# A change to a kernel

A Trainium2 kernel in Tile for eight cores. Each change is traced through the code before it is run; then its result is given, and at the end why.

## The inputs

From the reference program:

~~~python
D_MODEL = 1024
BATCH = 1
SEQ = 512
DEPTH = 2
N_MIXERS = 2
CHUNK = 128
GMLP_WIDTH = 2 * D_MODEL
GMLP_GROUPS = 8
GMLP_GROUP_DIM = GMLP_WIDTH // GMLP_GROUPS
FOX_HEAD_DIM = 64
FOX_HEADS = D_MODEL // FOX_HEAD_DIM
FOX_WIDTH = FOX_HEADS * FOX_HEAD_DIM
Q_BLOCK = 128
D_FF = 4 * D_MODEL
N_GMLP = (DEPTH + 1) // 2
N_FOX = DEPTH // 2
RMS_EPS = 1e-6
LN_EPS = 1e-5
kernel_name = "hybrid_gmlp_fox_sqrelu_trunk"
_drawn_inputs = setup_float32
def setup_float32(seed: int = 0) -> dict:
    key = jax.random.key(0)
    ks = jax.random.split(key, 20)
    f32 = jnp.float32
    D, E, G, W, H, Dh = D_MODEL, GMLP_WIDTH, GMLP_GROUPS, FOX_WIDTH, FOX_HEADS, FOX_HEAD_DIM
    nrm = lambda k, shape, s: jax.random.normal(k, shape, f32) * s
    x = nrm(ks[0], (BATCH, SEQ, D), 1.0)
    gmlp_w_in = nrm(ks[1], (N_GMLP, D, 2 * E), D ** -0.5)
    gmlp_ln_g = 1.0 + nrm(ks[2], (N_GMLP, E), 0.02)
    gmlp_ln_b = nrm(ks[3], (N_GMLP, E), 0.02)
    gmlp_w_s = nrm(ks[4], (N_GMLP, G, CHUNK, CHUNK), CHUNK ** -0.5)
    gmlp_b_s = 1.0 + nrm(ks[5], (N_GMLP, G, CHUNK), 0.1)
    gmlp_w_out = nrm(ks[6], (N_GMLP, E, D), E ** -0.5)
    fox_w_in = nrm(ks[7], (N_FOX, D, 4 * W + H), D ** -0.5)
    fox_b_f = jnp.linspace(0.0, 4.0, H, dtype=f32)[None, :] + nrm(ks[8], (N_FOX, H), 0.1)
    fox_q_g = 1.0 + nrm(ks[9], (N_FOX, Dh), 0.02)
    fox_k_g = 1.0 + nrm(ks[10], (N_FOX, Dh), 0.02)
    fox_w_out = nrm(ks[11], (N_FOX, W, D), W ** -0.5)
    mix_norm_g = 1.0 + nrm(ks[12], (DEPTH, D), 0.02)
    mlp_norm_g = 1.0 + nrm(ks[13], (DEPTH, D), 0.02)
    mlp_w1 = nrm(ks[14], (DEPTH, D, D_FF), D ** -0.5)
    mlp_w2 = nrm(ks[15], (DEPTH, D_FF, D), D_FF ** -0.5)
    return {"x": x, "gmlp_w_in": gmlp_w_in, "gmlp_ln_g": gmlp_ln_g, "gmlp_ln_b": gmlp_ln_b,
            "gmlp_w_s": gmlp_w_s, "gmlp_b_s": gmlp_b_s, "gmlp_w_out": gmlp_w_out,
            "fox_w_in": fox_w_in, "fox_b_f": fox_b_f, "fox_q_g": fox_q_g, "fox_k_g": fox_k_g,
            "fox_w_out": fox_w_out, "mix_norm_g": mix_norm_g, "mlp_norm_g": mlp_norm_g,
            "mlp_w1": mlp_w1, "mlp_w2": mlp_w2}
def setup_float32(seed=0):
    import zlib
    import numpy as np
    out = dict(_drawn_inputs(seed))
    spreads = {}
    factors = {'gmlp_ln_g': 6.803,
     'gmlp_ln_b': 7.147,
     'fox_q_g': 8.0,
     'fox_k_g': 8.0,
     'mix_norm_g': 3.215}
    for name, (base, spread) in spreads.items():
        noise = np.random.default_rng([zlib.crc32(name.encode()), seed]).standard_normal(out[name].shape)
        drawn = base * np.exp(spread * noise) if base else spread * noise
        out[name] = __import__('jax').numpy.asarray(drawn.astype(out[name].dtype))
    for name, factor in factors.items():
        out[name] = (out[name] * factor).astype(out[name].dtype)
    return out
def setup_inputs():
    return {k: jnp.asarray(v).astype(jnp.bfloat16) for k, v in setup_float32(0).items()}
~~~

## The kernel

This version passes the check below. Lines that stand in the diff are not repeated here, as marked.

~~~python
from concourse import bass, mybir
BF = mybir.dt.bfloat16
F32 = mybir.dt.float32
ALU = mybir.AluOpType
ACTF = mybir.ActivationFunctionType
# ... lines 6 to 11 stand in the diff
        "gmlp_ln_g": (None, ALL8),
        "gmlp_ln_b": (None, ALL8),
        "gmlp_w_s": (None, ALL8, None, None),
        "gmlp_b_s": (None, ALL8, None),
        "gmlp_w_out": (None, ALL8, None),
        "fox_b_f": (None, ALL8),
        "fox_w_out": (None, ALL8, None),
# ... lines 19 to 24 stand in the diff
    out = outs[0]
    with (
        tc.sbuf_pool(name="w", bufs=1) as wp,
        tc.sbuf_pool(name="rx", bufs=1) as rp,
        tc.sbuf_pool(name="act", bufs=2) as ap_,
        tc.psum_pool(name="pa", bufs=4) as pa,
        tc.psum_pool(name="pb", bufs=4) as pb,
    ):
        uid = [0]
        def one(shape, dt, name):
            return wp.tile(shape, dt, name=name)
        def psa(shape, dt=F32):
            uid[0] += 1
            return pa.tile(shape, dt, name=f"pa{uid[0]}", tag="a")
        def psb(shape, dt=F32):
            uid[0] += 1
            return pb.tile(shape, dt, name=f"pb{uid[0]}", tag="b")
        def tmp(shape, dt, tag, bufs=2):
            uid[0] += 1
            return ap_.tile(shape, dt, name=f"{tag}{uid[0]}", tag=tag, bufs=bufs)
# ... lines 45 to 122 stand in the diff
        V.tensor_copy(cols[:, 0:16], ct[:])
        gmix0 = cols[:, 0:8]
        gmix1 = cols[:, 8:16]
        gmlp0 = cols[:, 16:24]
        gmlp1 = cols[:, 24:32]
        qg, kg, bs = cols[:, 32:33], cols[:, 33:34], cols[:, 34:35]
        def bc(ap2, shape):
# ... lines 130 to 352 stand in the diff
                    mm(sc[:, n - 128 : n], ident[:], cmask[:], start=False, stop=True)
# ... lines 354 to 416 stand in the diff
~~~

## The check

Each version is built for the chip and then run in the instruction-level simulator with its race detector on. The run must end, and the outputs must be finite and agree with the reference within bounds. A version can fail by a data race, a semaphore race, a deadlock, NaN or inf, wrong values, a read of memory that it has not written, or a refusal by the build. The simulator fills memory that was never written with NaN and refuses most reads of bytes that still belong to an earlier tile. Tile gives a tile its slot at its first write; tiles of one tag take their slots in the order in which the code first writes them, while other ready work may be reordered; a deadlock over slots is found when the kernel is built.

## Change 1, to the kernel above

~~~diff
--- before.py
+++ after.py
@@ -6,6 +6,7 @@
 AX = mybir.AxisListType
 GROUPS = [list(range(8))]
 NCH = 4
+I32 = mybir.dt.int32
 ALL8 = ("core_a", "core_b", "hbm")
 def input_shard_spec():
     return {
@@ -19,6 +20,15 @@
         "mlp_w1": (None, None, ALL8),
         "mlp_w2": (None, ALL8, None),
     }
+ORDER = (
+    "G1a.0 G1a.1 G1b.0 G1b.1 G1a.2 G1a.3 G1b.2 G2a.0 G1b.3 G2b.0 G2a.1 G2c.0 G2b.1 G2c.1 G2a.2 G2b.2 R0.0 "
+    "G2c.2 R0.1 G2a.3 S0.0 G2b.3 S0.1 M1.0 G2c.3 R0.2 M1.1 M2.0 R0.3 M1.2 M2.1 R1.0 S0.2 M1.3 S1.0 M2.2 "
+    "R1.1 S0.3 S1.1 M2.3 F1.0 R1.2 F1.1 S1.2 R1.3 F2.0 S1.3 F3.0 F2.1 F1.2 F4.0 F1.3 F3.1 F5.0 F2.2 F6.0 "
+    "F7.0 F4.1 F3.2 F2.3 F5.1 F6.1 R2.0 F7.1 F4.2 F3.3 S2.0 F5.2 F6.2 F7.2 R2.1 F4.3 S2.1 F5.3 N1.0 F6.3 "
+    "R2.2 F7.3 N1.1 S2.2 N2.0 R2.3 N2.1 S2.3 N1.2 R3.0 R3.1 N1.3 N2.2 N2.3 OUT.0 OUT.1 R3.2 R3.3 OUT.2 "
+    "OUT.3 "
+)
+PACE = {"G1b": 2, "G2c": 3, "M1": 4, "M2": 3, "F1": 3, "F7": 3}
 def kernel(tc, ins, outs):
     nc = tc.nc
     V, S, G, PE, SY = nc.vector, nc.scalar, nc.gpsimd, nc.tensor, nc.sync
@@ -45,78 +55,87 @@
         mm = PE.matmul
         sp_pid = SY.partition_id()
         dv_pid = V.partition_id()
+        SYNC = mybir.DependencyInfo(mybir.DependencyClass.Sync, mybir.DependencyReason.DATA)
         xt = [one([128, 1024], BF, f"xt{c}") for c in range(NCH)]
         rows = one([128, 128], BF, "rows")
-        SY.dma_start(out=xt[0][:], in_=ins["x"][0, 0:128, :])
         gin = one([128, 8, 512], BF, "gin")
         gin_src = ins["gmlp_w_in"][0].rearrange("(k p) f -> p k f", p=128)
+        SY.dma_start(out=xt[0][:], in_=ins["x"][0, 0:128, :])
         SY.dma_start(out=rows[0:16, :], in_=ins["mix_norm_g"].rearrange("i (k p) -> (i k) p", p=128))
-        SY.dma_start(out=gin[:, :, 256:512], in_=gin_src[:, :, bass.ds(sp_pid * 256 + 2048, 256)])
-        SY.dma_start(out=gin[:, :, 0:256], in_=gin_src[:, :, bass.ds(sp_pid * 256, 256)])
-        for c in range(1, NCH):
-            SY.dma_start(out=xt[c][:], in_=ins["x"][0, 128 * c : 128 * c + 128, :])
-        SY.dma_start(out=rows[16:32, :], in_=ins["mlp_norm_g"].rearrange("i (k p) -> (i k) p", p=128))
-        for h in range(2):
-            SY.dma_start(out=rows[32:33, 64 * h : 64 * h + 64], in_=ins["fox_q_g"][0:1, :])
-            SY.dma_start(out=rows[33:34, 64 * h : 64 * h + 64], in_=ins["fox_k_g"][0:1, :])
-        SY.dma_start(out=rows[34:35, :], in_=ins["gmlp_b_s"][0])
+        for q in range(2):
+            ks = slice(4 * q, 4 * q + 4)
+            for j in (1, 0):
+                SY.dma_start(out=gin[:, ks, 256 * j : 256 * j + 256], in_=gin_src[:, ks, bass.ds(sp_pid * 256 + 2048 * j, 256)])
+            SY.dma_start(out=xt[1 + q][:], in_=ins["x"][0, 128 * q + 128 : 128 * q + 256, :])
+        SY.dma_start(out=xt[3][:], in_=ins["x"][0, 384:512, :])
         ws_raw = one([128, 128], BF, "ws_raw")
         SY.dma_start(out=ws_raw[:], in_=ins["gmlp_w_s"][0, 0])
         lng = one([128, 256], BF, "lng")
         lnb = one([128, 256], BF, "lnb")
         SY.dma_start(out=lng[:], in_=ins["gmlp_ln_g"][0].partition_broadcast(128))
         SY.dma_start(out=lnb[:], in_=ins["gmlp_ln_b"][0].partition_broadcast(128))
+        SY.dma_start(out=rows[34:35, :], in_=ins["gmlp_b_s"][0])
+        SY.dma_start(out=rows[16:32, :], in_=ins["mlp_norm_g"].rearrange("i (k p) -> (i k) p", p=128))
+        SY.dma_start(out=rows[32:33, 0:64], in_=ins["fox_q_g"][0:1, :])
+        SY.dma_start(out=rows[33:34, 0:64], in_=ins["fox_k_g"][0:1, :])
+        gout = one([128, 2, 1024], BF, "gout")
+        gout_src = ins["gmlp_w_out"][0].rearrange("(k p) f -> p k f", p=128)
+        w1 = [one([128, 8, 512], BF, f"w1_{i}") for i in range(2)]
+        w2 = [one([128, 4, 1024], BF, f"w2_{i}") for i in range(2)]
+        fw = one([128, 8, 512], BF, "fw")
+        ff = one([128, 8, 2], BF, "ff")
+        fout = one([128, 1024], BF, "fout")
         bf_bc = one([128, 2], BF, "bf_bc")
-        SY.dma_start(out=bf_bc[:], in_=ins["fox_b_f"][0].partition_broadcast(128))
-        gout = one([128, 2, 1024], BF, "gout")
-        SY.dma_start(out=gout[:], in_=ins["gmlp_w_out"][0].rearrange("(k p) f -> p k f", p=128))
-        w1, w2 = [], []
+        fsrc = ins["fox_w_in"][0].rearrange("(k p) f -> p k f", p=128)
+        late = []
+        def later(o, i):
+            late.append((o, i))
+        for q in range(2):
+            later(gout[:, q], gout_src[:, q])
         def load_mlp(i):
-            a = one([128, 8, 512], BF, f"w1_{i}")
-            b = one([128, 4, 1024], BF, f"w2_{i}")
             sa = ins["mlp_w1"][i].rearrange("(k p) f -> p k f", p=128)
             sb = ins["mlp_w2"][i].rearrange("(k p) f -> p k f", p=128)
-            for q in range(2):
-                SY.dma_start(out=a[:, 4 * q : 4 * q + 4, :], in_=sa[:, 4 * q : 4 * q + 4, :])
-            for q in range(2):
-                SY.dma_start(out=b[:, 2 * q : 2 * q + 2, :], in_=sb[:, 2 * q : 2 * q + 2, :])
-            w1.append(a)
-            w2.append(b)
+            for q in range(4):
+                later(w1[i][:, 2 * q : 2 * q + 2, :], sa[:, 2 * q : 2 * q + 2, :])
+            for q in range(4):
+                later(w2[i][:, q], sb[:, q])
         load_mlp(0)
-        fw = one([128, 8, 4, 128], BF, "fw")
-        ff = one([128, 8, 2], BF, "ff")
-        fsrc = ins["fox_w_in"][0].rearrange("(k p) f -> p k f", p=128)
+        later(bf_bc[:], ins["fox_b_f"][0].partition_broadcast(128))
         for j in range(4):
-            SY.dma_start(out=fw[:, :, j, :], in_=fsrc[:, :, bass.ds(sp_pid * 128 + 1024 * j, 128)])
-        SY.dma_start(out=ff[:], in_=fsrc[:, :, bass.ds(sp_pid * 2 + 4096, 2)])
-        fout = one([128, 1024], BF, "fout")
-        SY.dma_start(out=fout[:], in_=ins["fox_w_out"][0])
+            later(fw[:, :, 128 * j : 128 * j + 128], fsrc[:, :, bass.ds(sp_pid * 128 + 1024 * j, 128)])
+        later(ff[:], fsrc[:, :, bass.ds(sp_pid * 2 + 4096, 2)])
+        later(fout[:], ins["fox_w_out"][0])
         load_mlp(1)
+        def load(n, gate):
+            for _ in range(n):
+                if late:
+                    o, i = late.pop(0)
+                    d = SY.dma_start(out=o, in_=i)
+                    if gate is not None:
+                        tc.add_manual_dep(d.ins, gate.ins.name, SYNC, reason="pace the weight loads")
+        warm = one([128, 2], F32, "warm")
+        V.memset(warm[:], 0.0)
+        S.activation(warm[:, 1:2], warm[:, 0:1], ACTF.Gelu_apprx_tanh)
         ident = one([128, 128], BF, "ident")
+        identf = one([128, 128], F32, "identf")
         ones = one([128, 128], BF, "ones")
-        bones = one([128, 128], BF, "bones")
-        tri = one([128, 128], BF, "tri")
+        trif = one([128, 128], F32, "trif")
         cmask = one([128, 128], BF, "cmask")
-        mhalf = one([128, 1], F32, "mhalf")
-        eps6 = one([128, 1], F32, "eps6")
         G.memset(ident[:], 0.0)
         G.affine_select(out=ident[:], in_=ident[:], pattern=[[-1, 128]], compare_op=ALU.not_equal, fill=1.0, base=0, channel_multiplier=1)
-        G.memset(mhalf[:], -0.5)
-        V.memset(eps6[:], 1e-6)
         V.memset(ones[:], 1.0)
-        V.memset(bones[:], 0.0)
-        V.memset(bones[0:64, 0:64], 1.0)
-        V.memset(bones[64:128, 64:128], 1.0)
-        G.affine_select(out=tri[:], in_=ones[:], pattern=[[1, 128]], compare_op=ALU.is_ge, fill=0.0, base=0, channel_multiplier=-1)
         V.memset(cmask[:], 0.0)
-        G.affine_select(out=cmask[:], in_=cmask[:], pattern=[[-1, 128]], compare_op=ALU.is_ge, fill=-1e30, base=0, channel_multiplier=1)
+        V.memset(trif[:], 1.0)
+        V.tensor_copy(identf[:], ident[:])
         wsm = one([128, 128], BF, "wsm")
         G.affine_select(out=wsm[:], in_=ws_raw[:], pattern=[[-1, 128]], compare_op=ALU.is_ge, fill=0.0, base=0, channel_multiplier=1)
+        G.affine_select(out=trif[:], in_=trif[:], pattern=[[1, 128]], compare_op=ALU.is_ge, fill=0.0, base=0, channel_multiplier=-1)
+        G.affine_select(out=cmask[:], in_=cmask[:], pattern=[[-1, 128]], compare_op=ALU.is_ge, fill=-1e30, base=0, channel_multiplier=1)
         qp = [one([128, 2, 128], BF, f"qp{c}") for c in range(NCH)]
-        vp = [one([128, 2, 128], BF, f"vp{c}") for c in range(NCH)]
+        xpad = [one([128, 8, 128], BF, f"xpad{c}") for c in range(NCH)]
         for c in range(NCH):
-            V.memset(qp[c][:], 0.0)
-            V.memset(vp[c][:], 0.0)
+            G.memset(qp[c][:], 0.0)
+            G.memset(xpad[c][:], 0.0)
         cols = one([128, 40], F32, "cols")
         ct = psa([128, 16], BF)
         PE.transpose(ct[:], rows[0:16, :], ident[0:16, 0:16])
@@ -130,223 +149,256 @@
             return ap2.unsqueeze(2).to_broadcast(shape)
         def bcm(ap2, shape):
             return ap2.unsqueeze(1).to_broadcast(shape)
+        def rsqrt1(x256, tag):
+            y = tmp([128, 1], F32, tag + "y", 4)
+            t = tmp([128, 1], F32, tag + "t", 4)
+            V.tensor_scalar(y[:].bitcast(I32), x256.bitcast(I32), -0.5, 1597463007.0, ALU.mult, ALU.add)
+            for k in (-3.0, -12.0):
+                V.tensor_scalar(t[:], y[:], y[:], x256, ALU.mult, ALU.mult)
+                V.scalar_tensor_tensor(y[:], t[:], k, y[:], ALU.add, ALU.mult)
+            return y
+        def rsqrtn(x256, n, tag):
+            y = tmp([128, n], F32, tag + "y", 4)
+            t = tmp([128, n], F32, tag + "t", 4)
+            V.tensor_scalar(y[:].bitcast(I32), x256.bitcast(I32), -0.5, 1597463007.0, ALU.mult, ALU.add)
+            for k in (-3.0, -12.0):
+                V.tensor_tensor(t[:], y[:], y[:], ALU.mult)
+                V.tensor_tensor(t[:], t[:], x256, ALU.mult)
+                V.scalar_tensor_tensor(y[:], t[:], k, y[:], ALU.add, ALU.mult)
+            return y
         rs = {}
         ag = {}
         for s in range(4):
             for c in range(NCH):
                 rs[s, c] = rp.tile([128, 8, 128], BF, name=f"rs{s}_{c}")
-                ag[s, c] = rp.tile([128, 8, 128], BF, name=f"ag{s}_{c}")
+                ag[s, c] = rp.tile([128, 1024], BF, name=f"ag{s}_{c}")
         st = [rp.tile([128, 8, 6], F32, name=f"st{c}") for c in range(NCH)]
         souts = [t[:] for t in (*rs.values(), *ag.values(), *st)]
         nsem = 32 + NCH
         xo = [one([128, 8, 16], F32, f"xo{c}") for c in range(NCH)]
+        z = [one([128, 512], BF, f"z{c}") for c in range(NCH)]
+        vt = [one([128, 128], BF, f"vt{c}") for c in range(NCH)]
+        kT = one([128, 512], BF, "kT")
+        cbn = one([128, 2, 512], F32, "cbn")
+        wsT = one([128, 128], BF, "wsT")
         with tc.collective(replica_groups=GROUPS, shared_outs=souts, sems=nsem) as cc:
             sems = iter(cc.sems)
             def bcast(dst, src, pat, kind):
                 sem = next(sems)
                 inc = cc.remote_dma_broadcast_einops(dst, src, remote_sem=sem, **{kind: pat})
                 cc.wait_inc(sem, inc, acquire=[dst])
-            z = [one([128, 512], BF, f"z{c}") for c in range(NCH)]
-            for c in range(NCH):
+            live = {}
+            def G1a(c):
                 sq = tmp([128, 1024], BF, "sqx", 1)
                 ssx = tmp([128, 1], F32, "ssx", 4)
-                S.activation(sq[:], xt[c][:], ACTF.Square, accum_out=ssx[:])
-                ms = tmp([128, 1], F32, "msx", 4)
-                V.tensor_scalar(ms[:], ssx[:], 1.0 / 1024, 1e-6, ALU.mult, ALU.add)
-                rstd = tmp([128, 1], F32, "rstdx", 4)
-                G.tensor_tensor(rstd[:], ms[:], mhalf[:], ALU.pow)
                 xps = psa([128, 8, 128], BF)
                 for k in range(8):
                     PE.transpose(xps[:, k, :], xt[c][:, 128 * k : 128 * k + 128], ident[:])
                 hT = tmp([128, 8, 128], BF, "hT", 2)
-                V.tensor_tensor(hT[:], xps[:], bc(gmix0, [128, 8, 128]), ALU.mult)
+                V.tensor_tensor(hT[:, 0:4], xps[:, 0:4], bc(gmix0[:, 0:4], [128, 4, 128]), ALU.mult)
+                for k in range(4, 8):
+                    S.activation(hT[:, k], xps[:, k], ACTF.Copy, scale=gmix0[:, k : k + 1])
+                S.activation(sq[:], xt[c][:], ACTF.Square, accum_out=ssx[:])
+                ms = tmp([128, 1], F32, "msx", 4)
+                V.tensor_scalar(ms[:], ssx[:], 0.25, 2.56e-4, ALU.mult, ALU.add)
+                rstd = rsqrt1(ms[:], "rx")
                 V.tensor_copy(xo[c][:], xps[:, :, bass.ds(dv_pid * 16, 16)])
+                live["g1", c] = hT, rstd
+            def G1b(c):
+                hT, rstd = live["g1", c]
                 uv = psa([128, 512])
                 for k in range(8):
                     mm(uv[:], hT[:, k, :], gin[:, k, :], start=(k == 0), stop=(k == 7))
                 S.activation(z[c][:], uv[:], ACTF.Gelu_apprx_tanh, scale=rstd[:])
                 bst = tmp([128, 6], F32, "bst", 4)
-                V.bn_stats(bst[:], z[c][:, 256:512])
+                gate = V.bn_stats(bst[:], z[c][:, 256:512])
                 bcast(st[c][:], bst[:], "R p f -> S p R f", "repeat")
-            ct3 = psa([128, 36], BF)
-            PE.transpose(ct3[:, 0:35], rows[0:35, :], ident[0:35, 0:35])
-            V.tensor_copy(cols[:, 16:35], ct3[:, 16:35])
-            V.tensor_scalar(qg, qg, 0.125, None, ALU.mult)
-            wsT = one([128, 128], BF, "wsT")
-            wps = psa([128, 128], BF)
-            PE.transpose(wps[:], wsm[:], ident[:])
-            V.tensor_copy(wsT[:], wps[:])
+                return gate
+            def CONST():
+                V.tensor_copy(rows[32:34, 64:128], rows[32:34, 0:64])
+                ct3 = psa([128, 36], BF)
+                PE.transpose(ct3[:, 0:35], rows[0:35, :], ident[0:35, 0:35])
+                V.tensor_copy(cols[:, 16:35], ct3[:, 16:35])
+                wps = psa([128, 128], BF)
+                PE.transpose(wps[:], wsm[:], ident[:])
+                V.tensor_copy(wsT[:], wps[:])
             def evac_a2a(s, c, pA, pB):
                 snd = tmp([128, 8, 8, 16], BF, "snd", 3)
                 sv = snd[:].rearrange("p s d t -> p d s t")
-                S.activation(sv[:, 0:4], pA[:].rearrange("p d (s t) -> p d s t", s=8), ACTF.Copy)
+                gate = S.activation(sv[:, 0:4], pA[:].rearrange("p d (s t) -> p d s t", s=8), ACTF.Copy)
                 V.tensor_copy(sv[:, 4:8], pB[:].rearrange("p d (s t) -> p d s t", s=8))
                 bcast(rs[s, c][:], snd[:].rearrange("p s d t -> p s (d t)"), "R p S f -> S p R f", "rearrange")
+                return gate
             def reduce_rs(s, c):
-                y = tmp([128, 8, 16], F32, "y", 3)
-                V.tensor_reduce(
-                    y[:].rearrange("p d t -> p (d t)"), rs[s, c][:].rearrange("p r f -> p f r"), AX.X, ALU.add
-                )
-                return y
+                yp = psa([128, 128])
+                for r in range(8):
+                    mm(yp[:], ident[:], rs[s, c][:, r, :], start=(r == 0), stop=(r == 7))
+                return yp[:].rearrange("p (d t) -> p d t", d=8)
             def sumsq(c):
                 sq = tmp([128, 8, 16], BF, "sqo", 3)
-                V.tensor_tensor(sq[:], xo[c][:], xo[c][:], ALU.mult)
+                S.activation(sq[:], xo[c][:], ACTF.Square)
+                return sq
+            def ssum(sq):
                 ss = psa([128, 16])
                 for k in range(8):
                     mm(ss[:], ones[:], sq[:, k, :], start=(k == 0), stop=(k == 7))
                 return ss
             def send_h(s, c, h):
-                bcast(ag[s, c][:], h[:].rearrange("p d t -> p (d t)"), "R p f -> S p R f", "repeat")
-            def norm_deferred(s, c, g):
-                h = tmp([128, 8, 16], BF, "h", 4)
-                V.tensor_tensor(h[:], xo[c][:], bc(g, [128, 8, 16]), ALU.mult)
+                bcast(ag[s, c][:].rearrange("p (r f) -> p r f", r=8), h[:].rearrange("p t d -> p (t d)"), "R p f -> S p R f", "repeat")
+            def hview(h):
+                return h[:].rearrange("p t d -> p d t")
+            def rhs(s, c, k):
+                return ag[s, c][:].rearrange("p (n d) -> p d n", d=8)[:, k]
+            def norm_full(s, c, g, sq):
+                ss = ssum(sq)
+                ms = tmp([128, 16], F32, "msn", 3)
+                V.tensor_scalar(ms[:], ss[:], 0.25, 2.56e-4, ALU.mult, ALU.add)
+                r = rsqrtn(ms[:], 16, "rn")
+                h = tmp([128, 16, 8], BF, "h", 4)
+                V.tensor_tensor(hview(h), live["xg", c][:], bcm(r[:], [128, 8, 16]), ALU.mult)
                 send_h(s, c, h)
-                ss = sumsq(c)
-                r2 = one([128, 16], F32, f"r2_{s}_{c}")
-                V.tensor_scalar(r2[:], ss[:], 1.0 / 1024, 1e-6, ALU.mult, ALU.add)
-                V.reciprocal(r2[:], r2[:])
-                return r2
-            def norm_full(s, c, g):
-                ss = sumsq(c)
-                lt = tmp([128, 16], F32, "lt", 3)
-                S.activation(lt[:], ss[:], ACTF.Ln, scale=1.0 / 1024, bias=eps6[:])
-                r = tmp([128, 16], F32, "r", 3)
-                S.activation(r[:], lt[:], ACTF.Exp, scale=-0.5)
-                xg = tmp([128, 8, 16], F32, "xg", 3)
-                V.tensor_tensor(xg[:], xo[c][:], bc(g, [128, 8, 16]), ALU.mult)
-                h = tmp([128, 8, 16], BF, "h", 4)
-                V.tensor_tensor(h[:], xg[:], bcm(r[:], [128, 8, 16]), ALU.mult)
-                send_h(s, c, h)
-            def rhs(s, c, k):
-                return ag[s, c][:].rearrange("p r (d t) -> p d r t", d=8)[:, k]
-            r2s = {}
-            for c in range(NCH):
+            def G2a(c):
                 mv = tmp([128, 2], F32, "mv", 3)
                 V.bn_aggr(mv[:], st[c][:].rearrange("p r f -> p (r f)"))
-                ve = tmp([128, 1], F32, "ve", 3)
-                V.tensor_scalar(ve[:], mv[:, 1:2], 1e-5, None, ALU.add)
-                rv = tmp([128, 1], F32, "rv", 3)
-                G.tensor_tensor(rv[:], ve[:], mhalf[:], ALU.pow)
                 v1 = tmp([128, 256], F32, "v1")
                 V.scalar_tensor_tensor(v1[:], z[c][:, 256:512], mv[:, 0:1], lng[:], ALU.subtract, ALU.mult)
+                ve = tmp([128, 1], F32, "ve", 3)
+                V.tensor_scalar(ve[:], mv[:, 1:2], 256.0, 2.56e-3, ALU.mult, ALU.add)
+                rv = rsqrt1(ve[:], "rv")
                 vn = tmp([128, 256], BF, "vn")
                 V.scalar_tensor_tensor(vn[:], v1[:], rv[:], lnb[:], ALU.mult, ALU.add)
                 sp = psa([128, 256])
                 mm(sp[:], wsT[:], vn[:], start=True, stop=True)
                 o = tmp([128, 256], BF, "o")
                 V.scalar_tensor_tensor(o[:], sp[:], bs, z[c][:, 0:256], ALU.add, ALU.mult)
+                live["o", c] = o
+            def G2b(c):
                 ops = psa([128, 2, 128], BF)
                 for j in range(2):
-                    PE.transpose(ops[:, j, :], o[:, 128 * j : 128 * j + 128], ident[:])
+                    PE.transpose(ops[:, j, :], live["o", c][:, 128 * j : 128 * j + 128], ident[:])
                 oT = tmp([128, 2, 128], BF, "oT")
                 S.activation(oT[:], ops[:], ACTF.Copy)
+                live["oT", c] = oT
+            def G2c(c):
+                oT = live["oT", c]
                 pp = [psb([128, 4, 128]) for _ in range(2)]
                 for d in range(8):
                     for k in range(2):
                         mm(pp[d // 4][:, d % 4, :], gout[:, k, 128 * d : 128 * d + 128], oT[:, k, :], start=(k == 0), stop=(k == 1))
-                evac_a2a(0, c, *pp)
-            def gmlp_tail(c):
+                return evac_a2a(0, c, *pp)
+            def R0(c):
                 y = reduce_rs(0, c)
-                V.tensor_tensor(xo[c][:], xo[c][:], y[:], ALU.add)
-                r2s[c] = norm_deferred(0, c, gmlp0)
+                V.tensor_tensor(xo[c][:], xo[c][:], y, ALU.add)
+                h = tmp([128, 16, 8], BF, "h", 4)
+                V.tensor_tensor(hview(h), xo[c][:], bc(gmlp0, [128, 8, 16]), ALU.mult)
+                send_h(0, c, h)
+                live["sq", c] = sumsq(c)
+            def S0(c):
+                ss = ssum(live["sq", c])
+                r2 = tmp([128, 16], F32, "r2", 4)
+                V.tensor_scalar(r2[:], ss[:], 1.0 / 1024, 1e-6, ALU.mult, ALU.add)
+                V.reciprocal(r2[:], r2[:])
+                live["r2", c] = r2
             def m1(s, i, c):
                 hp = psa([128, 4, 128])
                 for f in range(4):
                     for k in range(8):
                         mm(hp[:, f, :], w1[i][:, k, 128 * f : 128 * f + 128], rhs(s, c, k), start=(k == 0), stop=(k == 7))
                 r = tmp([128, 4, 128], BF, "relu")
-                S.activation(r[:], hp[:], ACTF.Relu)
-                a = tmp([128, 4, 128], BF, "sqr", 3)
+                gate = S.activation(r[:], hp[:], ACTF.Relu)
+                a = tmp([128, 4, 128], BF, "sqr", 4)
                 V.tensor_tensor(a[:], r[:], r[:], ALU.mult)
-                return a
-            def m2(s, i, c, a):
+                live["a", c] = a
+                return gate
+            def M1(c):
+                return m1(0, 0, c)
+            def N1(c):
+                return m1(2, 1, c)
+            def M2(c):
+                a = live["a", c]
                 pp = [psb([128, 4, 128]) for _ in range(2)]
                 for d in range(8):
                     for k in range(4):
-                        mm(pp[d // 4][:, d % 4, :], w2[i][:, k, 128 * d : 128 * d + 128], a[:, k, :], start=(k == 0), stop=(k == 3))
-                evac_a2a(s, c, *pp)
-            def mlp_res(s, c):
-                y = reduce_rs(s, c)
+                        mm(pp[d // 4][:, d % 4, :], w2[0][:, k, 128 * d : 128 * d + 128], a[:, k, :], start=(k == 0), stop=(k == 3))
+                return evac_a2a(1, c, *pp)
+            def R1(c):
+                y = reduce_rs(1, c)
                 y2 = tmp([128, 8, 16], F32, "y2", 3)
-                V.tensor_tensor(y2[:], y[:], bcm(r2s[c][:], [128, 8, 16]), ALU.mult)
+                V.tensor_tensor(y2[:], y, bcm(live["r2", c][:], [128, 8, 16]), ALU.mult)
                 V.tensor_tensor(xo[c][:], xo[c][:], y2[:], ALU.add)
-            acts = {}
-            for c in range(NCH):
-                gmlp_tail(c)
-                acts[c] = m1(0, 0, c)
-                if c:
-                    m2(1, 0, c - 1, acts[c - 1])
-            m2(1, 0, 3, acts[3])
-            kT = one([128, 512], BF, "kT")
-            cbn = one([128, 2, 512], F32, "cbn")
-            gps, ogs = {}, {}
-            def f1(c):
-                mlp_res(1, c)
-                norm_full(1, c, gmix1)
-                hc = tmp([128, 8, 128], BF, "hc")
-                V.tensor_copy(
-                    hc[:].rearrange("p d (r t) -> p r d t", r=8), ag[1, c][:].rearrange("p r (d t) -> p r d t", d=8)
-                )
-                qk = psa([128, 3, 128])
-                for j, jj in enumerate((0, 1, 3)):
-                    for k in range(8):
-                        mm(qk[:, j, :], fw[:, k, jj, :], hc[:, k, :], start=(k == 0), stop=(k == 7))
-                vf = psa([128, 130])
+                live["sq", c] = sumsq(c)
+                xg = tmp([128, 8, 16], F32, "xg", 3)
+                V.tensor_tensor(xg[:], xo[c][:], bc(gmix1, [128, 8, 16]), ALU.mult)
+                live["xg", c] = xg
+            def S1(c):
+                norm_full(1, c, gmix1, live["sq", c])
+            def F1(c):
+                pj = psa([128, 512])
                 for k in range(8):
-                    mm(vf[:, 0:128], hc[:, k, :], fw[:, k, 2, :], start=(k == 0), stop=(k == 7))
+                    mm(pj[:], rhs(1, c, k), fw[:, k, :], start=(k == 0), stop=(k == 7))
+                fl = psa([128, 2])
                 for k in range(8):
-                    mm(vf[:, 128:130], hc[:, k, :], ff[:, k, :], start=(k == 0), stop=(k == 7))
+                    mm(fl[:], rhs(1, c, k), ff[:, k, :], start=(k == 0), stop=(k == 7))
+                ss = tmp([128, 4], F32, "ssq", 3)
+                for j in range(4):
+                    sq = tmp([128, 64], F32, "sqq", 2)
+                    S.activation(sq[:], pj[:, 64 * j : 64 * j + 64], ACTF.Square, accum_out=ss[:, j : j + 1])
+                ms = tmp([128, 4], F32, "msq", 3)
+                V.tensor_scalar(ms[:], ss[:], 4.0, 2.56e-4, ALU.mult, ALU.add)
+                rq = rsqrtn(ms[:], 4, "rq")
+                qn = tmp([128, 4, 64], F32, "qn")
+                V.tensor_tensor(qn[:], pj[:, 0:256].rearrange("p (j f) -> p j f", j=4), bc(rq[:], [128, 4, 64]), ALU.mult)
+                u = tmp([128, 2], F32, "u")
+                V.tensor_tensor(u[:], fl[:], bf_bc[:], ALU.add)
+                e = tmp([128, 2], F32, "e")
+                V.scalar_tensor_tensor(e[:], u[:], -1.0, u[:], ALU.mult, ALU.min)
+                S.activation(e[:], e[:], ACTF.Exp)
+                gate = S.activation(vt[c][:], pj[:, 256:384], ACTF.Copy)
+                sg = tmp([128, 128], F32, "sg", 3)
+                S.activation(sg[:], pj[:, 384:512], ACTF.Tanh, scale=0.5)
+                V.tensor_scalar(sg[:], sg[:], 0.5, 0.5, ALU.mult, ALU.add)
+                live["sg", c] = sg
+                nu = tmp([128, 2], F32, "nu")
+                V.scalar_tensor_tensor(nu[:], e[:], 6.0, e[:], ALU.add, ALU.mult)
+                de = tmp([128, 2], F32, "de")
+                V.tensor_scalar(de[:], e[:], 4.0, 6.0, ALU.mult, ALU.add)
+                V.reciprocal(de[:], de[:])
+                y0 = tmp([128, 2], F32, "y0")
+                V.tensor_tensor(y0[:], nu[:], de[:], ALU.mult)
+                E = tmp([128, 2], F32, "E")
+                S.activation(E[:], y0[:], ACTF.Exp)
+                num = tmp([128, 2], F32, "num")
+                V.scalar_tensor_tensor(num[:], e[:], 1.0, E[:], ALU.add, ALU.subtract)
+                den = tmp([128, 2], F32, "den")
+                V.scalar_tensor_tensor(den[:], e[:], 1.0, E[:], ALU.add, ALU.add)
+                V.reciprocal(den[:], den[:])
+                V.tensor_tensor(num[:], num[:], den[:], ALU.mult)
+                V.scalar_tensor_tensor(y0[:], num[:], 2.0, y0[:], ALU.mult, ALU.add)
+                nl = tmp([128, 2], F32, "nl")
+                V.tensor_scalar(u[:], u[:], 0.0, None, ALU.min)
+                V.tensor_tensor(nl[:], y0[:], u[:], ALU.subtract)
+                live["qn", c] = qn, nl
+                return gate
+            def F2(c):
+                qn, nl = live["qn", c]
+                qkT = psa([128, 2, 128])
+                for j in range(2):
+                    PE.transpose(qkT[:, j, :], qn[:, 2 * j : 2 * j + 2, :].rearrange("p a b -> p (a b)"), identf[:])
                 for h in range(2):
-                    S.activation(vp[c][:, h, 64 * h : 64 * h + 64], vf[:, 64 * h : 64 * h + 64], ACTF.Copy)
-                u = tmp([128, 2], F32, "u")
-                V.tensor_tensor(u[:], vf[:, 128:130], bf_bc[:], ALU.add)
-                na = tmp([128, 2], F32, "na")
-                V.scalar_tensor_tensor(na[:], u[:], -1.0, u[:], ALU.mult, ALU.min)
-                S.activation(na[:], na[:], ACTF.Exp)
-                S.activation(na[:], na[:], ACTF.Ln, bias=1.0)
-                nl = tmp([128, 2], F32, "nl")
-                mu = tmp([128, 2], F32, "mu")
-                V.tensor_scalar(mu[:], u[:], 0.0, None, ALU.min)
-                V.tensor_tensor(nl[:], na[:], mu[:], ALU.subtract)
-                hi = tmp([128, 2], BF, "hi")
-                V.tensor_copy(hi[:], nl[:])
-                lo = tmp([128, 2], F32, "lo")
-                V.tensor_tensor(lo[:], nl[:], hi[:], ALU.subtract)
-                hib = tmp([128, 2, 128], BF, "hib")
-                lob = tmp([128, 2, 128], BF, "lob")
-                V.tensor_copy(hib[:], bc(hi[:], [128, 2, 128]))
-                V.tensor_copy(lob[:], bc(lo[:], [128, 2, 128]))
+                    hs = slice(64 * h, 64 * h + 64)
+                    V.tensor_scalar(qp[c][hs, h, :], qkT[hs, 0, :], qg[hs], 0.125, ALU.mult, ALU.mult)
+                S.activation(kT[:, 128 * c : 128 * c + 128], qkT[:, 1, :], ACTF.Copy, scale=kg)
                 cb = psa([128, 2, 128])
                 for h in range(2):
-                    mm(cb[:, h, :], hib[:, h, :], tri[:], start=True, stop=False)
-                    mm(cb[:, h, :], lob[:, h, :], tri[:], start=False, stop=True)
+                    mm(cb[:, h, :], nl[:, h : h + 1].to_broadcast([128, 128]), trif[:], start=True, stop=True)
                 dst = cbn[:, :, 128 * c : 128 * c + 128]
                 if c == 0:
                     V.tensor_copy(dst, cb[:])
                 else:
                     V.tensor_tensor(dst, cb[:], cbn[:, :, 128 * c - 1 : 128 * c].to_broadcast([128, 2, 128]), ALU.add)
-                sq = tmp([128, 2, 128], BF, "sqqk")
-                S.activation(sq[:], qk[:, 0:2, :], ACTF.Square)
-                ss = psa([128, 2, 128])
-                mm(ss[:], bones[:], sq[:], start=True, stop=True)
-                lt = tmp([128, 2, 128], F32, "ltqk")
-                S.activation(lt[:], ss[:], ACTF.Ln, scale=1.0 / 64, bias=eps6[:])
-                rq = tmp([128, 2, 128], F32, "rqk")
-                S.activation(rq[:], lt[:], ACTF.Exp, scale=-0.5)
-                for h in range(2):
-                    hs = slice(64 * h, 64 * h + 64)
-                    V.scalar_tensor_tensor(qp[c][hs, h, :], qk[hs, 0, :], qg[hs], rq[hs, 0, :], ALU.mult, ALU.mult)
-                V.scalar_tensor_tensor(kT[:, 128 * c : 128 * c + 128], qk[:, 1, :], kg, rq[:, 1, :], ALU.mult, ALU.mult)
-                e = tmp([128, 128], F32, "eg", 3)
-                S.activation(e[:], qk[:, 2, :], ACTF.Exp, scale=-1.0)
-                V.tensor_scalar(e[:], e[:], 1.0, None, ALU.add)
-                sg = tmp([128, 128], F32, "sg", 4)
-                V.reciprocal(sg[:], e[:])
-                gps[c] = sg
-            def attn(c):
+            def F3(c):
                 n = 128 * (c + 1)
-                oT = psb([128, 128])
-                pts = []
+                res = []
                 for h in range(2):
                     sc = psa([128, 512])
                     mm(sc[:, 0:n], qp[c][:, h, :], kT[:, 0:n], start=True, stop=False)
@@ -354,63 +406,89 @@
                     L = tmp([128, 512], F32, "L", 2)
                     nm = tmp([128, 1], F32, "nm", 4)
                     V.tensor_tensor_reduce(L[:, 0:n], sc[:, 0:n], cbn[:, h, 0:n], -1.0, 3e38, ALU.add, ALU.min, nm[:])
-                    P = tmp([128, 512], BF, "P", 2)
-                    rsum = tmp([128, 1], F32, "rsum", 4)
+                    P = tmp([128, 512], BF, "P", 4)
+                    rsum = tmp([128, 1], F32, "rsum", 6)
                     S.activation(P[:, 0:n], L[:, 0:n], ACTF.Exp, scale=-1.0, bias=nm[:], accum_out=rsum[:])
-                    ri = tmp([128, 1], F32, "ri", 4)
-                    V.reciprocal(ri[:], rsum[:])
-                    dg = tmp([128, 128], BF, "dg", 3)
-                    V.tensor_scalar(dg[:], ident[:], ri[:], None, ALU.mult)
-                    pt = psa([128, 4, 128])
+                    V.reciprocal(rsum[:], rsum[:])
+                    res.append((P, rsum))
+                live["P", c] = res
+            def F4(c):
+                pts = []
+                pt = psa([128, 8, 128], BF)
+                for h in range(2):
+                    P, _ = live["P", c][h]
                     for j in range(c + 1):
-                        mm(pt[:, j, :], P[:, 128 * j : 128 * j + 128], dg[:], start=True, stop=True)
-                    PT = tmp([128, 4, 128], BF, "PT", 3)
+                        PE.transpose(pt[:, 4 * h + j, :], P[:, 128 * j : 128 * j + 128], ident[:])
+                    PT = tmp([128, 4, 128], BF, "PT", 4)
                     if h == 0:
                         S.activation(PT[:, 0 : c + 1, :], pt[:, 0 : c + 1, :], ACTF.Copy)
                     else:
-                        V.tensor_copy(PT[:, 0 : c + 1, :], pt[:, 0 : c + 1, :])
+                        V.tensor_copy(PT[:, 0 : c + 1, :], pt[:, 4 : 5 + c, :])
                     pts.append(PT)
+                live["PT", c] = pts
+            def F5(c):
+                ot = psa([128, 128])
+                og = tmp([128, 128], BF, "og")
                 for h in range(2):
+                    hs = slice(64 * h, 64 * h + 64)
                     for j in range(c + 1):
-                        mm(oT[:], vp[j][:, h, :], pts[h][:, j, :], start=(h == 0 and j == 0), stop=(h == 1 and j == c))
-                og = tmp([128, 128], BF, "og")
-                V.tensor_tensor(og[:], oT[:], gps[c][:], ALU.mult)
+                        mm(ot[:, hs], live["PT", c][h][:, j, :], vt[j][:, hs], start=(j == 0), stop=(j == c))
+                    V.scalar_tensor_tensor(og[:, hs], ot[:, hs], live["P", c][h][1][:], live["sg", c][:, hs], ALU.mult, ALU.mult)
+                live["og", c] = og
+            def F6(c):
+                ogp = psa([128, 128], BF)
+                PE.transpose(ogp[:], live["og", c][:], ident[:])
+                ogT = tmp([128, 128], BF, "ogT")
+                S.activation(ogT[:], ogp[:], ACTF.Copy)
+                live["ogT", c] = ogT
+            def F7(c):
                 pp = [psb([128, 4, 128]) for _ in range(2)]
                 for d in range(8):
-                    mm(pp[d // 4][:, d % 4, :], fout[:, 128 * d : 128 * d + 128], og[:], start=True, stop=True)
-                evac_a2a(2, c, *pp)
-            for c in range(NCH):
-                f1(c)
-                if c:
-                    attn(c - 1)
-            attn(3)
-            def fox_tail(c):
+                    mm(pp[d // 4][:, d % 4, :], fout[:, 128 * d : 128 * d + 128], live["ogT", c][:], start=True, stop=True)
+                return evac_a2a(2, c, *pp)
+            def R2(c):
                 y = reduce_rs(2, c)
-                V.tensor_tensor(xo[c][:], xo[c][:], y[:], ALU.add)
-                r2s[c] = norm_deferred(2, c, gmlp1)
-            def fin(c):
-                mlp_res(3, c)
-                h = tmp([128, 8, 16], BF, "h", 4)
-                V.tensor_copy(h[:], xo[c][:])
-                send_h(3, c, h)
-                hc = tmp([128, 8, 128], BF, "hc")
-                V.tensor_copy(
-                    hc[:].rearrange("p d (r t) -> p r d t", r=8), ag[3, c][:].rearrange("p r (d t) -> p r d t", d=8)
-                )
-                tps = psb([128, 8, 128], BF)
-                for d in range(8):
-                    PE.transpose(tps[:, d, :], hc[:, d, :], ident[:])
-                ot = tmp([128, 8, 128], BF, "ot")
-                S.activation(ot[:, 0:4], tps[:, 0:4], ACTF.Copy)
-                V.tensor_copy(ot[:, 4:8], tps[:, 4:8])
-                SY.dma_start(out=out[0, 128 * c : 128 * c + 128, :], in_=ot[:].rearrange("p d f -> p (d f)"))
-            for c in range(NCH):
-                fox_tail(c)
-                acts[c] = m1(2, 1, c)
-                if c:
-                    m2(3, 1, c - 1, acts[c - 1])
-                if c > 1:
-                    fin(c - 2)
-            m2(3, 1, 3, acts[3])
-            fin(2)
-            fin(3)
+                V.tensor_tensor(xo[c][:], xo[c][:], y, ALU.add)
+                live["sq", c] = sumsq(c)
+                xg = tmp([128, 8, 16], F32, "xg", 3)
+                V.tensor_tensor(xg[:], xo[c][:], bc(gmlp1, [128, 8, 16]), ALU.mult)
+                live["xg", c] = xg
+            def S2(c):
+                norm_full(2, c, gmlp1, live["sq", c])
+                V.tensor_copy(xpad[c][:, :, bass.ds(dv_pid * 16, 16)], xo[c][:])
+            def N2(c):
+                a = live["a", c]
+                snd = tmp([128, 8, 128], BF, "snd2", 2)
+                for q in range(2):
+                    pp = psb([128, 4, 128])
+                    for k in range(4):
+                        mm(pp[:], a[:, k, :], w2[1][:, k, 512 * q : 512 * q + 512], start=(k == 0), stop=False)
+                    for d in range(4):
+                        mm(pp[:, d, :], xpad[c][:, 4 * q + d, :], ident[:], start=False, stop=(d == 3))
+                    if q == 0:
+                        S.activation(snd[:, 0:4], pp[:], ACTF.Copy)
+                    else:
+                        V.tensor_copy(snd[:, 4:8], pp[:])
+                bcast(rs[3, c][:], snd[:], "R p S f -> S p R f", "rearrange")
+            def R3(c):
+                yp = psa([128, 128])
+                for r in range(8):
+                    mm(yp[:], ident[:], rs[3, c][:, r, :], start=(r == 0), stop=(r == 7))
+                h = tmp([128, 128], BF, "hlast", 2)
+                V.tensor_copy(h[:], yp[:])
+                bcast(ag[3, c][:].rearrange("p (r f) -> p r f", r=8), h[:], "R p f -> S p R f", "repeat")
+            def OUT(c):
+                SY.dma_start(out=out[0, 128 * c : 128 * c + 128, :], in_=ag[3, c][:])
+            stages = dict(G1a=G1a, G1b=G1b, G2a=G2a, G2b=G2b, G2c=G2c, R0=R0, S0=S0, M1=M1, M2=M2, R1=R1, S1=S1)
+            stages.update(F1=F1, F2=F2, F3=F3, F4=F4, F5=F5, F6=F6, F7=F7, R2=R2, S2=S2, N1=N1, N2=N2, R3=R3, OUT=OUT)
+            done = set()
+            for item in ORDER.split():
+                name, c = item.split(".")
+                gate = stages[name](int(c))
+                done.add(item)
+                if item == "G1b.1":
+                    CONST()
+                if item == "G1b.3":
+                    S.activation(warm[:, 1:2], z[3][:, 0:1], ACTF.Exp)
+                if name in PACE:
+                    load(PACE[name], gate)
~~~

### Trace

1. Hunks in order.
 - Header: adds `I32`, `ORDER`, `PACE`.
 - Loads: `gin` is split by k halves; 25 weight DMAs go into `late`, gated by `tc.add_manual_dep`.
 - Constants: adds `identf`, `trif`, `warm`, `xpad`; drops `vp`, `bones`, `tri`, `mhalf`, `eps6`.
 - `rsqrt1`/`rsqrtn` replace `pow` and Ln/Exp.
 - `ag` becomes [128,1024]; `h` becomes [p,t,d].
 - Stages G1a to OUT communicate through `live`; `reduce_rs` moves to PE; F1 to F7 are rewritten token-major; the second MLP sends token-major with the residual through `xpad`.
 - Driver: a loop over `ORDER`.

2. Inverse square root. Seed: `-0.5*bits + 1597463007`, about 1/sqrt(X). The page on the Vector engine in the Trainium skill says integer operands are converted to fp32, exact only below 2^24; the loss is around 64 units in the bit pattern, negligible in a seed. First step, k=-3: (t-3)y = -2y'. Then t = 4t', and k=-12 gives (4t'-12)(-2y') = 16y''. With X=256m the result is 1/sqrt(m). Scales: 0.25 = 256/1024, 4.0 = 256/64, eps 2.56e-4 = 256e-6, and 2.56e-3 = 256e-5 for the layer norm. All agree. Two Newton steps leave an error near 5e-6.

3. Are late weights traced before their readers? The queue is gout 2, w1_0 4, w2_0 4, bf_bc 1, fw 4, ff 1, fout 1, w1_1 4, w2_1 4 = 25. G1b.0 loads gout; G1b.1 and G1b.2 load w1_0; G1b.3 loads w2_0 q0-1; G2c.0 loads w2_0 q2-3 and bf_bc; G2c.1 loads fw 0-2; G2c.2 loads fw 3, ff, fout; G2c.3 loads w1_1 0-2; M1.0 loads four; M1.1 the last. G2c.0, M1.0, M2.0, F1.0, F7.0 and N1.0 all come later in `ORDER`. The gate is an earlier instruction that needs no later DMA, so no cycle appears.

4. Constants. `rows[32:34, 64:128]` is copied on Vector from 0:64, start partition 32 on both sides, before the transpose of `rows[0:35, :]`; every byte is written. CONST runs after G1b.1, before G2a.0 reads `wsT` and `bs`. The dropped 0.125 on `qg` returns in F2's `qg[hs], 0.125, ALU.mult, ALU.mult`. Partitions 64:128 match on input, output and scalar.

5. Semaphores: st 4, then rs and ag 4 each for four s: 4+32 = 36 = `nsem`. Each shared buffer receives one broadcast, and `cc.wait_inc(... acquire=[dst])` is kept. Program order is the same on all cores and each send precedes its wait.

6. Layouts. `ag` column is r*128+t*8+d, so `"p (n d) -> p d n"` gives n=16r+t, the token, for block k=d. F1's four 128-column groups are q, k, v, gate, as before. In N2 `pp` is [tokens, 512]; block 4q+d goes to core S; R3 sums eight parts and `ag[3,c]` column r*128+f is the output feature. `xpad` is nonzero only in this core's 16 tokens, so the residual is added once over eight cores. No r2 is needed: S2 sends a normalised h.

7. Log-sigmoid: e=exp(-|u|); y0=e(e+6)/(4e+6); then y0+2(1+e-E)/(1+e+E); minus min(u,0). This is log(1+e^-u), with denominators at least 2. Gate: 0.5tanh(g/2)+0.5. Finite.

8. PSUM. N2: `start=(k == 0)` writes the whole 2 KiB bank, then `start=False` adds into quarter regions whose bits are set, on the rule in the PSUM page of the Trainium skill. The kept `mm(sc[:, n - 128 : n], ..., start=False, stop=True)` has the same partial close. F5: h=1's start clears bits, not h=0's finished data. F4's pt is 8*128*2 = 2 KiB. Vector operations take at most one PSUM tensor input (R1: y; F5: ot). Fp32 transposes write F32. The stationary `nl...to_broadcast` has column step 0, a free-dimension step, and both operands are F32.

9. Slots across stages. `hT` 2: G1b.0 and G1b.1 precede G1a.2. `sqo` 3: the peak is R0.2, R0.3, R1.0, three. `qn`, `nl` 2: F1.0, F1.1, then F2.0, F2.1 before F1.2. P 4, rsum 6, PT 4, sqr 4, r2 4 hold.

10. `sg` has 3 slots, yet F1.0, F1.1, F1.2, F1.3 all precede F5.0, the first reader that frees one. Is that a deadlock? F1.3's Tanh waits for F5.0's second `scalar_tensor_tensor`, which needs `ot`, `PT`, `vt[0]`, `sg0`; none depends on F1.3. `ot` needs a slot of tag a: F1.3's pj is held by the Tanh, fl is freed by the add into u, and F3.1's two sc are freed by `tensor_tensor_reduce`.

11. A strict ring of four would give `ot` pj's slot and close a cycle. Tile takes slots from a free pool, so the slot of fl or sc serves. Ready work passes the blocked Tanh; F3.1 and F5.0 rest on F2.1 and F4.0, already done. The wait resolves.

12. Space, bytes per partition. One-tiles: 90112 (weights, xt and gin 65,000 odd; xpad 8192; z and cbn 4096 each). rx: 65536+768 = 66304. act: sqx 2048, hT 4096, snd 6144, sqo 768, h 1024, v1/vn/o/oT 5120, relu 2048, sqr 4096, y2+xg 3072, qn 2048, sqq 512, sg 1536, L+P+PT 12288, og+ogT 1024, snd2 4096, hlast 512, [128,16] tags 960, 76 small tiles at 32 = 2432: 53824. Total 210240 against about 212,800: about 2,600 spare. The old kernel totals about 208.6 thousand by the same count.

13. Removed code: the Pool `pow`, `hc` copies and `tri` have no remaining reader. `load` gates and `warm` read only written tiles; `z[3]` is written in G1b.3.

14. Weighing: no certain fault was found. The riskiest new access is F1.3's fourth `sg` write over three slots; it is closed by F5.0's `live["sg", c][:, hs]` read being independent of F1.3 and by tag a still having free slots. Second is the space margin of about 2,600 bytes. The forecast is a pass, with a slot deadlock as the main alternative.

Verdict before the run: it passes the check (chance of passing: 77 in 100).

### Result

The version passed the check.

## Why change 1 passed

A near version read memory that it had not written, or went out of bounds:

~~~text
concourse.bass_interp.WorkerFailure: Worker process crashed during simulation: 1 (exit code 1), 2 (exit code 1), 3 (exit code 1), 4 (exit code 1), 5 (exit code 1), 6 (exit code 1), 7 (exit code 1), 8 (exit code 1)
Worker 1 raised RuntimeError: Attempt to read data for sbuf tensor wsT_237 (id: 90) accessed memory that's uninitialized
(The other workers' errors are in this exception's `raised`, and on stderr.)
~~~

From that version to this one:

~~~diff
--- before.py
+++ after.py
@@ -77,4 +77,6 @@
         SY.dma_start(out=rows[34:35, :], in_=ins["gmlp_b_s"][0])
         SY.dma_start(out=rows[16:32, :], in_=ins["mlp_norm_g"].rearrange("i (k p) -> (i k) p", p=128))
+        SY.dma_start(out=rows[32:33, 0:64], in_=ins["fox_q_g"][0:1, :])
+        SY.dma_start(out=rows[33:34, 0:64], in_=ins["fox_k_g"][0:1, :])
         gout = one([128, 2, 1024], BF, "gout")
         gout_src = ins["gmlp_w_out"][0].rearrange("(k p) f -> p k f", p=128)
@@ -99,7 +101,4 @@
                 later(w2[i][:, q], sb[:, q])
         load_mlp(0)
-        for h in range(2):
-            later(rows[32:33, 64 * h : 64 * h + 64], ins["fox_q_g"][0:1, :])
-            later(rows[33:34, 64 * h : 64 * h + 64], ins["fox_k_g"][0:1, :])
         later(bf_bc[:], ins["fox_b_f"][0].partition_broadcast(128))
         for j in range(4):
@@ -217,4 +216,5 @@
                 return gate
             def CONST():
+                V.tensor_copy(rows[32:34, 64:128], rows[32:34, 0:64])
                 ct3 = psa([128, 36], BF)
                 PE.transpose(ct3[:, 0:35], rows[0:35, :], ident[0:35, 0:35])
@@ -487,6 +487,7 @@
                 gate = stages[name](int(c))
                 done.add(item)
+                if item == "G1b.1":
+                    CONST()
                 if item == "G1b.3":
-                    CONST()
                     S.activation(warm[:, 1:2], z[3][:, 0:1], ACTF.Exp)
                 if name in PACE:
~~~

`G2a` runs `mm(sp[:], wsT[:], vn[:], start=True, stop=True)` and takes `bs` from `cols`. Both are filled only inside `CONST()`, which no entry of `ORDER` names; the driver loop calls it by hand. `ORDER` reads "G1b.1 G1a.2 G1a.3 G1b.2 G2a.0 G1b.3", so the call must come before G2a.0. The passing version has `if item == "G1b.1":` followed by `CONST()`, three items before G1b.2 and four before G2a.0.

The near version called `CONST()` under `if item == "G1b.3":`, one item after G2a.0. There the matmul was written before any write of `wsT`, so there was no earlier write for it to depend on. Tile orders a read only behind writes already traced, so the later `V.tensor_copy(wsT[:], wps[:])` could not serve it. The message names `wsT_237` and "uninitialized", which pins that tensor; that G2a.0's matmul is the reader follows from the code, where it is the only read of `wsT` traced before `CONST()`.

The other hunks go with the earlier call. `CONST()` transposes `rows[0:35, :]`, and in the near version the loads of `rows[32:34]` stood in `late` behind ten weight loads, of which six had been issued when `CONST()` ran. That was another unwritten read, which the message does not name.

That this never-written read is refused comes from the check and the message; the order comes from the code. The old kernel had the same `wsT` write, protected by standing in straight-line code ahead of the loop that read it.

On a chip. No chip run of this version is shown, and a pass in the simulator leaves that open.

The trace in hindsight. Step 4 decided it: "CONST runs after G1b.1, before G2a.0 reads `wsT` and `bs`". The closing step ranked `sg` and space as riskier.

Step 3 is false in "G2c.3 loads w1_1 0-2": `ORDER` has M1.0 before G2c.3, so M1.0 loads all four w1_1 pieces and G2c.3 loads w2_1 q0-2. Its conclusion stands.

Step 12 is false in "about 208.6 thousand" for the old kernel (209,600). Its "weights, xt and gin 65,000 odd" holds when every loaded parameter is counted (65,088 bytes); the large matrices with xt and gin alone are 63,520. Its total of 210,240 recounts correctly.

Step 11 rested on Tile taking any free slot of a tag, which the printed code does not show; the pass agrees with that and settles that no slot deadlock was found and that the space sufficed.

To carry over. When straight-line setup becomes a function called from a stage schedule, find its call's place in the order string and check that it precedes the first stage that reads each tile it fills.
